# A change to a kernel

A Trainium2 kernel in raw Bass. Each change is traced through the code before it is run; then its result is given, and at the end why.

## The inputs

From the reference program:

~~~python
D_MODEL = 1024
BATCH = 1
SEQ = 256
DEPTH = 1
N_META = 16
EPS = 1e-5
SSD_HEAD_DIM = 64
SSD_WIDTH = D_MODEL
SSD_HEADS = SSD_WIDTH // SSD_HEAD_DIM
SSD_GROUPS = 2
SSD_STATE = 128
SSD_CONV = 4
SSD_CHUNK = 128
GLA_HEADS = 4
GLA_K_WIDTH = D_MODEL // 2
GLA_V_WIDTH = D_MODEL
GLA_KEY_DIM = GLA_K_WIDTH // GLA_HEADS
GLA_VAL_DIM = GLA_V_WIDTH // GLA_HEADS
GLA_RANK = 16
GLA_TAU = 16.0
GLA_CHUNK = 16
MIX_WIDTH = SSD_WIDTH + GLA_V_WIDTH
XBC_WIDTH = SSD_WIDTH + 2 * SSD_GROUPS * SSD_STATE
IN_WIDTH = SSD_WIDTH + XBC_WIDTH + SSD_HEADS + 2 * GLA_K_WIDTH + 2 * GLA_V_WIDTH + GLA_RANK
N_EXPERTS = 32
TOP_K = 4
D_FF = D_MODEL
SWIGLU_LIMIT = 7.0
SWIGLU_ALPHA = 1.702
MOE_BLOCK = 256
kernel_name = "hymba_ssd_gla_moe_block"
_drawn_inputs = setup_inputs
def setup_inputs(seed: int = 0) -> dict:
    key = jax.random.key(seed)
    ks = jax.random.split(key, 24)
    f32 = jnp.float32
    nrm = lambda k, shape, scale: jax.random.normal(k, shape, f32) * scale
    dt = jnp.exp(jax.random.uniform(ks[6], (DEPTH, SSD_HEADS), f32)
                 * (math.log(0.1) - math.log(1e-3)) + math.log(1e-3))
    return {
        'x': nrm(ks[0], (BATCH, SEQ, D_MODEL), 1.0),
        'meta_tokens': nrm(ks[1], (N_META, D_MODEL), 1.0),
        'mix_norm_w': 1.0 + nrm(ks[2], (DEPTH, D_MODEL), 0.02),
        'w_in': nrm(ks[3], (DEPTH, D_MODEL, IN_WIDTH), D_MODEL ** -0.5),
        'conv_w': nrm(ks[4], (DEPTH, SSD_CONV, XBC_WIDTH), SSD_CONV ** -0.5),
        'conv_b': nrm(ks[5], (DEPTH, XBC_WIDTH), 0.01),
        'dt_bias': dt + jnp.log(-jnp.expm1(-dt)),
        'a_log': jnp.log(jax.random.uniform(ks[7], (DEPTH, SSD_HEADS), f32, 1.0, 16.0)),
        'd_skip': 1.0 + nrm(ks[8], (DEPTH, SSD_HEADS), 0.1),
        'ssd_norm_w': 1.0 + nrm(ks[9], (DEPTH, SSD_WIDTH), 0.02),
        'w_decay_up': nrm(ks[10], (DEPTH, GLA_RANK, GLA_K_WIDTH), GLA_RANK ** -0.5),
        'b_decay': nrm(ks[11], (DEPTH, GLA_K_WIDTH), 0.01),
        'gla_norm_w': 1.0 + nrm(ks[12], (DEPTH, GLA_VAL_DIM), 0.02),
        'w_out': nrm(ks[13], (DEPTH, MIX_WIDTH, D_MODEL), MIX_WIDTH ** -0.5),
        'ffn_norm_w': 1.0 + nrm(ks[14], (DEPTH, D_MODEL), 0.02),
        'w_router': nrm(ks[15], (DEPTH, D_MODEL, N_EXPERTS), D_MODEL ** -0.5),
        'b_router': nrm(ks[16], (DEPTH, N_EXPERTS), 0.01),
        'w_gate_up': nrm(ks[17], (DEPTH, N_EXPERTS, D_MODEL, 2 * D_FF), D_MODEL ** -0.5),
        'b_gate_up': nrm(ks[18], (DEPTH, N_EXPERTS, 2 * D_FF), 0.01),
        'w_down': nrm(ks[19], (DEPTH, N_EXPERTS, D_FF, D_MODEL), D_FF ** -0.5),
        'b_down': nrm(ks[20], (DEPTH, N_EXPERTS, D_MODEL), 0.01),
        'final_norm_w': 1.0 + nrm(ks[21], (D_MODEL,), 0.02),
    }
def setup_inputs(seed=0):
    import zlib
    import numpy as np
    out = dict(_drawn_inputs(seed))
    spreads = {}
    factors = {'conv_b': 2.823,
     'b_decay': 5.173,
     'gla_norm_w': 2.747,
     'b_gate_up': 8.0,
     'b_down': 8.0,
     'final_norm_w': 7.57,
     'b_router': 2.935}
    for name, (base, spread) in spreads.items():
        noise = np.random.default_rng([zlib.crc32(name.encode()), seed]).standard_normal(out[name].shape)
        drawn = base * np.exp(spread * noise) if base else spread * noise
        out[name] = jnp.asarray(drawn.astype(out[name].dtype))
    for name, factor in factors.items():
        out[name] = (out[name] * factor).astype(out[name].dtype)
    return out
~~~

## The kernel

This version passes the check below. Parts that the changes do not touch are left out, as marked.

~~~python
from contextlib import ExitStack
import concourse.bass as bass
from concourse import mybir
F32 = mybir.dt.float32
F32R = mybir.dt.float32r
BF16 = mybir.dt.bfloat16
I32 = mybir.dt.int32
U32 = mybir.dt.uint32
ALU = mybir.AluOpType
ACT = mybir.ActivationFunctionType
AX_X = mybir.AxisListType.X
P = 128
D = 1024
KC = D // P
META = 16
SEQ = 256
T = META + SEQ
EPS = 1e-5
# ... lines 19 to 28 left out
GH = 4
CH = 16
NCH = T // CH
TAU = 16.0
NE = 32
TOPK = 4
LIMIT = 7.0
ALPHA = 1.702
# ... lines 37 to 43 stand in the diff
PACK = 416
PANELS = [XBC0 + D, XBC0, XBC0 + 512, Q0, K0, V0, V0 + 512, 0, 512, G0, G0 + 512]
NP = len(PANELS)
MIX_FILLS = NP + 4
FIRST = 8
NPJ = FIRST + 4 * NP
OWNER = "R" * 6 + "V" + "A" + "V" * 12 + "V" * 8 + "A" * 8 + "A" * 16
# ... lines 51 to 57 stand in the diff
def hybrid_moe_kernel(nc, x, meta, mix_w, w_in, conv_w, conv_b, dt_bias, a_log, d_skip, ssd_w, w_up,
                      b_decay, gla_w, w_out, ffn_w, w_router, b_router, w_gu, b_gu, w_dn, b_dn, fin_w, out):
    with ExitStack() as ctx:
        def sb(name, shape, dt=F32):
            return ctx.enter_context(nc.sbuf_tensor(name, shape, dt))
        def sem(name):
            return ctx.enter_context(nc.semaphore(name))
        def next_address():
            return -(-nc.sbuf_base // 32) * 32
        def over(name, shape, dt, address):
# ... lines 68 to 76 stand in the diff
        slot_no = sb("slot_no", [P, 2, SLOTS])
        par = sb("par", [P, P])
        small = sb("small", [P, 64])
        acsT = sb("acsT", [HEADS, 384])
# ... lines 81 to 90 stand in the diff
        wsm_parts = over("wsm_parts", [P, 2, 368], F32R, c_at)
        reg_v = sb("reg_v", [P, KC * T + P])
        reg_r = sb("reg_r", [P, 3 * D])
        reg_q = sb("reg_q", [P, GH * SEQ])
        reg_a = sb("reg_a", [P, 2 * GH * T])
        reg_s = sb("reg_s", [P, 6 * PACK])
        reg_m = sb("reg_m", [P, 16 * SEQ])
        tmp = sb("tmp", [P, 2, SEQ])
        sq = sb("sq", [P, 2, SEQ])
        par_rows = reg_v[:, 0:P]
        u_raw = reg_a[:, :].rearrange("p (k n) -> p k n", k=KC)
        wsm = reg_s[:, 4 * T:4 * T + 368]
        junk = reg_r[:, 0:D]
        headrow = reg_r[0:HEADS, D:3 * D].rearrange("p (h n) -> p h n", h=HEADS)
        resets = reg_s[:, 0:GH * T]
        dta = reg_m[0:HEADS, 0:4 * T].rearrange("p (a n) -> p a n", a=4)
        wup = reg_m[0:RANK, 4 * T:4 * T + 512]
# ... lines 108 to 114 stand in the diff
        kx = reg_x[:, :].rearrange("p (b h n) -> p b h n", b=2, h=GH)
        mh = uh[:, :, 0:SEQ]
        ml = ul[:, :, 0:SEQ]
        xbc = reg_c[:, 0:12 * T].rearrange("p (c n) -> p c n", c=12)
        vT = reg_v[:, 0:KC * T].rearrange("p (c n) -> p c n", c=KC)
# ... lines 120 to 128 left out
        mixed = reg_m[:, :].rearrange("p (c n) -> p c n", c=16)
# ... lines 130 to 146 left out
        before = tmp[:, 1, 0:P]
# ... lines 148 to 165 left out
        bk = [ctx.enter_context(nc.psum_tensor(f"bank{i}", [P, 512], F32)) for i in range(8)]
# ... lines 167 to 176 left out
        filled = [sem(f"filled{i}") for i in range(RING)]
        used = sem("used")
        consts = sem("consts")
# ... lines 180 to 191 left out
        wh_a = sem("wh_a")
        wl_v = sem("wl_v")
        wl_g = sem("wl_g")
        half_t = sem("half_t")
        mh_a = sem("mh_a")
        ml_g = sem("ml_g")
        wo_t = sem("wo_t")
        par_t = sem("par_t")
        pj_full = sem("pj_full")
        pj_v = sem("pj_v")
        pj_a = sem("pj_a")
# ... lines 203 to 214 left out
        xs_v = sem("xs_v")
# ... lines 216 to 226 left out
        sc_v = sem("sc_v")
        o_t = sem("o_t")
        o_a = sem("o_a")
# ... lines 230 to 235 stand in the diff
        h_v = sem("h_v")
        xn_v = sem("xn_v")
        xt_t = sem("xt_t")
# ... lines 239 to 267 left out
        def panel_halves(n):
            m = n - FIRST
            slot = ring[:, (m // 4) % MRING, :]
            if n < NPJ:
                w = slot.rearrange("p (k c) -> p k c", k=KC)[:, :, (m % 4) * P:(m % 4 + 1) * P]
                return w[:, 0:4, :], w[:, 4:8, :]
            w = slot[:, (m % 4) * D:(m % 4 + 1) * D]
            return w[:, 0:512].rearrange("p (k c) -> p k c", k=4), w[:, 512:D].rearrange("p (k c) -> p k c", k=4)
# ... lines 276 to 282 stand in the diff
        def sweeps(eng, one_sweep, most_ready):
            one_sweep(0)
            eng.wait_ge(table_v, most_ready)
            count = eng.value_load(most[0:1, 0:1])
# ... lines 287 to 293 stand in the diff
        def _(sp):
            sp.dma_start(x_rows, x[0].rearrange("(t p) n -> p t n", p=P)).then_inc(x_in, 16)
            sp.dma_start(meta_rows, meta).then_inc(x_in, 16)
            sp.wait_ge(cleared, 1)
            small_cols = wsm[:, 0:KC * 32].rearrange("p (k n) -> p k n", k=KC)
            sp.dma_start(small_cols[:, :, 0:HEADS],
# ... lines 300 to 302 left out
            sp.wait_ge(par_in, 6 * 16)
            sp.wait_ge(small_in, 4 * 16)
            for f in range(MIX_FILLS):
                if f >= MRING:
                    sp.wait_ge(pj_full, FIRST + 4 * (f - MRING + 1))
                if f < NP:
                    c = PANELS[f]
                    sp.dma_start(ring[:, f % MRING, :].rearrange("p (k n) -> p k n", k=KC),
                                 w_in[0, :, c:c + 512].rearrange("(k p) n -> p k n", p=P)).then_inc(filled[f % MRING], 16)
                else:
                    r = (f - NP) * 512
                    sp.dma_start(ring[:, f % MRING, :].rearrange("p (k n) -> p k n", k=4),
                                 w_out[0, r:r + 512, :].rearrange("(k p) n -> p k n", p=P)).then_inc(filled[f % MRING], 16)
# ... lines 316 to 324 stand in the diff
                            dst = slot.rearrange("p (k n) -> p k n", k=2)
# ... lines 326 to 332 stand in the diff
            sp.wait_ge(stored, 16)
        @block.gpsimd
        def _(pool):
            g = nc.gpsimd
            g.memset(ident[:, :], 0.0).then_inc(consts, 1)
            g.memset(ones[:, :], 1.0).then_inc(consts, 1)
            g.memset(par_rows[:, :], 0.0).then_inc(consts, 1)
            pool.wait_ge(consts, 3)
# ... lines 341 to 348 stand in the diff
                                pattern=[[1, TILES[t][1]]], channel_multiplier=-1).then_inc(consts, 1)
            g.affine_select(out=resets.rearrange("p (c n) -> p c n", n=CH), in_=resets.rearrange("p (c n) -> p c n", n=CH),
                            compare_op=ALU.is_gt, fill=0.0, base=0, pattern=[[0, GH * NCH], [1, CH]],
                            channel_multiplier=0).then_inc(consts, 1)
            g.iota(slot_no[:, :, :], [[0, 2], [1, SLOTS]], base=0, channel_multiplier=0,
                   allow_small_or_imprecise_dtypes=True).then_inc(consts, 1)
# ... lines 355 to 375 stand in the diff
                    if c >= 2:
                        pool.wait_ge(ss_t, c - 1)
                    g.tensor_tensor(sq[:, c % 2, :], mixed[:, c, :], mixed[:, c, :], ALU.mult).then_inc(sq_g, 1)
                if n == ZZ + 1:
                    pool.wait_ge(y_v, 8)
                    g.dma_start(ffnw, ffn_w.broadcast_to([P, D])).then_inc(ffnw_in, 16)
# ... lines 382 to 389 left out
                if GG + 1 <= n < GG + 5:
                    for c in (2 * (n - GG - 1), 2 * (n - GG - 1) + 1):
                        pool.wait_ge(o_a, c + 1)
                        pool.wait_ge(ss_t, c + 7)
                        g.tensor_tensor(sq[:, c % 2, :], mixed[:, 8 + c, :], mixed[:, 8 + c, :], ALU.mult).then_inc(sq_g, 1)
                if n == NPJ:
                    pool.wait_ge(z_v, 16)
                    g.dma_start(wr, w_router[0].rearrange("(k p) n -> p k n", p=P)).then_inc(router_in, 16)
                    g.dma_start(br, b_router.broadcast_to([P, NE])).then_inc(router_in, 16)
# ... lines 399 to 403 left out
                if k >= 0:
                    pool.wait_ge(mh_a, k + 1)
                    if k >= 8:
                        pool.wait_ge(wo_t, k - 7)
                    g.tensor_tensor(ml[:, k % 8, :], mixed[:, k, :], mh[:, k % 8, :].bitcast(F32), ALU.subtract).then_inc(ml_g, 1)
            pool.wait_ge(wo_t, 16)
            g.dma_start(finw, fin_w.unsqueeze(0).broadcast_to([P, D])).then_inc(finw_in, 16)
        @block.tensor
        def _(pe):
            mm = nc.tensor.matmul
            tr = nc.tensor.transpose
            pe.wait_ge(consts, 4)
            pe.wait_ge(par_in, 6 * 16)
            tr(bk[7][:, 0:P], par_rows[:, :], ident[:, :]).then_inc(par_t, 1)
            for n in range(6):
# ... lines 419 to 422 left out
                for j in range(4):
                    c = (4 * (n % 2) + j) * P
                    if t == 0:
                        last = tr(bk[n % 2][:, j * P:j * P + META], meta_rows[:, c:c + P], ident[0:META, 0:META])
                    else:
                        last = tr(bk[n % 2][:, j * P:(j + 1) * P], x_rows[:, t - 1, c:c + P], ident[:, :])
                last.then_inc(pj_full, 1)
# ... lines 430 to 441 stand in the diff
            for n in (6, 7):
                bank_free(n)
                for k in range(KC):
                    c = slice(32 * k + 16 * (n - 6), 32 * k + 16 * (n - 6) + P)
                    last = split_mm(bk[n % 2][:, 0:T], (wsm_parts[:, 0, c], wsm_parts[:, 1, c]), (uh[:, k, :], ul[:, k, :]),
                                    k == 0, k == KC - 1)
                last.then_inc(pj_full, 1)
# ... lines 449 to 453 left out
            def decay_up():
                pe.wait_ge(pj_a, 1)
                pe.wait_ge(small_in, 64)
                for h in range(GH):
                    if h >= 2:
                        pe.wait_ge(dec_v, h - 1)
                    mm(bk[2 + h % 2][:, 0:T], wup[:, h * P:(h + 1) * P], alr, start=True, stop=True).then_inc(dec_t, 1)
# ... lines 461 to 475 left out
            def xs_rows(g):
# ... lines 477 to 480 left out
                if g >= 2:
                    pe.wait_ge(xs_v, g - 1)
# ... lines 483 to 486 left out
            def head_step(s):
                if s < HEADS:
                    if s >= 2:
                        pe.wait_ge(seg_v, 3 * (s - 1))
                    else:
                        pe.wait_ge(dec_v, GH)
                        pe.wait_ge(cols_v, 4)
                    mm(bk[2 + s % 2][:, 0:SEQ], headrow[:, s, :], acsT[:, META:T], start=True, stop=True).then_inc(bc_t, 1)
                if s >= 2:
# ... lines 496 to 499 left out
                    if h == 0:
                        pe.wait_ge(xs_v, 6)
# ... lines 502 to 507 left out
            def v_to_rows(g):
                t, half = g // 2, g % 2
                if g == 0:
                    pe.wait_ge(pj_a, freed(VV + 7, "A"))
# ... lines 512 to 518 left out
            def gla_scores(j):
                pe.wait_ge(kx_v, j)
                if j == 1:
                    pe.wait_ge(y_v, 8)
                for h in range(GH):
                    q = qd[:, h, (j - 1) * CH:j * CH]
                    for t in range(3):
                        c0, n, q0 = TILES[t]
                        if (j - 1) * CH >= q0:
                            c = c0 + (j - 1) * CH - q0
                            last = mm(bk[SCB[h]][:, c:c + CH], kx[:, j % 2, h, t * P:(t + 1) * P], q, start=True, stop=True)
                last.then_inc(kx_t, 1)
            def gla_out(i):
                h = i // 2
                pe.wait_ge(sc_v, GH)
                if i == 0:
                    pe.wait_ge(vt_a, 6)
                if i >= 2:
                    pe.wait_ge(o_a, i - 1)
                for t in range(3):
                    cols, q = tile_queries(t)
                    last = mm(bk[2 + i % 2][:, q], v_rows[:, t, i * P:(i + 1) * P], sc[:, h, cols],
                              start=(t == 0), stop=(t == 2), skip_group_check=True)
# ... lines 542 to 555 stand in the diff
                t0 = 0 if n < QQ or KK <= n < ZZ else META
                for half, low in ((0, wl_v), (1, wl_g)):
# ... lines 558 to 565 stand in the diff
                if n == 14:
                    key_columns()
                if n == 18:
                    c_times_b()
                if n in (20, 21):
                    for g in range(3 * (n - 20), 3 * (n - 19)):
                        xs_rows(g)
                for s in HEAD_STEPS.get(n, ()):
# ... lines 574 to 581 stand in the diff
                    gla_out(i)
                if n in (GG, GG + 1):
                    sum_squares(6 + n - GG)
# ... lines 585 to 593 stand in the diff
                    cols = slice(half * 512, (half + 1) * 512)
                    for t in range(2):
# ... lines 596 to 603 stand in the diff
                t, half = i // 2, i % 2
                pe.wait_ge(xn_v, t + 1)
                for j in range(4):
                    c = (4 * half + j) * P
                    last = tr(bk[i][:, j * P:(j + 1) * P], xn[:, t, c:c + P], ident[:, :])
# ... lines 609 to 624 left out
            tr(bk[3][0:NE, P:2 * P], gates[:, 1, 0:NE], ident[:, :]).then_inc(rank_t, 1)
# ... lines 626 to 642 left out
            def sweep(p):
                if isinstance(p, int):
                    pe.wait_ge(part_a, 3)
                gather(p * (NE + 1) + 1)
# ... lines 647 to 654 stand in the diff
                            for up in range(2):
                                for half in range(2):
                                    last = mm(bk[up][half * SLOTS:(half + 1) * SLOTS, :], xg[:, k, :],
                                              w[:, kk, up * D + half * 512:up * D + (half + 1) * 512],
                                              start=(k == 0), stop=False, skip_group_check=True)
                        last.then_inc(used, 1)
# ... lines 661 to 674 left out
                    for j in range(4):
                        last = tr(bk[3][:, j * P:(j + 1) * P], actS[:, j * P:(j + 1) * P], ident[:, :])
                    last.then_inc(at_t, 1)
# ... lines 678 to 685 stand in the diff
                                last = mm(bk[2][half * SLOTS:(half + 1) * SLOTS, :], actT[:, j, i - 4, :],
                                          w[:, j, half * 512:(half + 1) * 512],
                                          start=(i == 4 and j == 0), stop=(i == 5 and j == 3), skip_group_check=True)
                        last.then_inc(used if i == 4 else yd_t, 1)
                    pe.wait_ge(ys_a, e + (p * NE + 1))
                    for t in range(2):
                        for half in range(2):
# ... lines 693 to 695 left out
                            if t == half == 0:
                                last.then_inc(used, 1)
# ... lines 698 to 700 left out
        def _(act):
            a = nc.scalar
            def copy(out, in_):
                return a.activation(out, in_, ACT.Copy)
            act.wait_ge(consts, 3)
            r = 0
            for src, n in ((mix_w.rearrange("a (c p) -> (a c) p", p=P), 8),
# ... lines 708 to 712 left out
                act.dma_start(par_rows[r:r + n, :], src).then_inc(par_in, 16)
# ... lines 714 to 725 left out
            a.activation(ssx[:, 3:6], ssx[:, 3:6], ACT.Sqrt).then_inc(ssx_a, 1)
            act.wait_ge(small_in, 64)
            a.activation(small[0:HEADS, 2:3], small[0:HEADS, 1:2], ACT.Exp).then_inc(sp_a, 1)
            for n in range(6):
# ... lines 730 to 732 left out
                copy(uh[:, 4 * (n % 2):4 * (n % 2) + 4, c:c + w], u_raw[:, 4 * (n % 2):4 * (n % 2) + 4, c:c + w]).then_inc(high_a, 1)
                if n == 1:
                    act.wait_ge(wsm_in, 32)
                    copy(wsm_parts[:, 0, :], wsm).then_inc(wsm_a, 1)
            def high_halves(n):
                m = n - FIRST
# ... lines 739 to 752 stand in the diff
            copy(alr, bk[1][0:RANK, 0:T]).then_inc(pj_a, 1)
            high_halves(FIRST + 2)
            act.wait_ge(sp_v, 1)
# ... lines 756 to 758 left out
            for n in range(FIRST + 3, FIRST + 7):
                high_halves(n)
            act.wait_ge(dec_v, 5)
# ... lines 762 to 783 stand in the diff
                for s in HEAD_STEPS.get(n, ()):
                    if s < HEADS:
                        act.wait_ge(seg_v, 3 * (s + 1))
                        a.activation(seg[:, s % 2, :], seg[:, s % 2, :], ACT.Exp).then_inc(exp_a, 1)
                if n >= ZZ:
                    act.wait_ge(pj_full, n + 1)
                    if n >= ZZ + 2:
                        act.wait_ge(z_v, n - ZZ - 1)
                    a.activation(tmp[:, n % 2, :], bk[n % 2][:, 0:SEQ], ACT.Silu).then_inc(pj_a, 1)
                if ZZ <= n < ZZ + 6:
                    g = n - ZZ
                    act.wait_ge(vt_t, g + 1)
                    copy(v_rows[:, g // 2, (g % 2) * 512:(g % 2 + 1) * 512], bk[5][:, :]).then_inc(vt_a, 1)
                for i in OT_STEPS.get(n, ()):
# ... lines 798 to 812 stand in the diff
                a.activation(spare, x_rows[:, t, :], ACT.Square, accum_out=ssx[:, t:t + 1]).then_inc(ssx_a, 1)
                act.wait_ge(ssx_a, 5 + t)
            act.wait_ge(ssx_v, 2)
            a.activation(ssx[:, 2:4], ssx[:, 2:4], ACT.Sqrt).then_inc(ssx_a, 1)
# ... lines 817 to 820 left out
            copy(parts[:, 0, :, :], xn).then_inc(part_a, 1)
            act.wait_ge(part_v, 1)
            copy(parts[:, 1, :, :], xn).then_inc(part_a, 1)
            act.wait_ge(part_v, 2)
            copy(parts[:, 2, :, :], xn).then_inc(part_a, 1)
# ... lines 826 to 828 left out
            def sweep(p):
                act.wait_ge(gath_t, p * (NE + 1) + 1)
                copy(xg, bk[3][:, :].rearrange("p (k s) -> p k s", k=KC)).then_inc(xg_a, 1)
                with act.Fori(0, NE) as e:
# ... lines 833 to 835 left out
                    copy(gT, bk[2][:, 0:2 * P]).then_inc(gt_a, 1)
                    act.wait_ge(gath_t, e + (p * (NE + 1) + 2))
                    copy(xg, bk[3][:, :].rearrange("p (k s) -> p k s", k=KC)).then_inc(xg_a, 1)
                    act.wait_ge(yd_t, e + (p * NE + 1))
                    copy(yS, bk[2][:, :]).then_inc(ys_a, 1)
# ... lines 841 to 846 left out
            a.activation(ssx[:, 2:4], ssx[:, 2:4], ACT.Sqrt).then_inc(fin_a, 1)
        @block.vector
        def _(dve):
            v = nc.vector
            links = [0]
            def link(ins):
                links[0] += 1
                ins.then_inc(v_link, 1)
                dve.wait_ge(v_link, links[0])
# ... lines 856 to 864 left out
            v.tensor_scalar(ssx[:, 3:6], ssx[:, 0:3], 1.0 / D, EPS, ALU.mult, ALU.add).then_inc(ssx_v, 1)
            dve.wait_ge(ssx_a, 4)
            link(v.reciprocal(ssx[:, 3:6], ssx[:, 3:6]))
            v.tensor_scalar(meta_rows, meta_rows, ssx[0:META, 3:4], None, ALU.mult).then_inc(x_norm, 1)
            for t in range(2):
                v.tensor_scalar(x_rows[:, t, :], x_rows[:, t, :], ssx[:, 4 + t:5 + t], None, ALU.mult).then_inc(x_norm, 1)
# ... lines 871 to 876 stand in the diff
                dve.wait_ge(high_a, n + 1)
# ... lines 878 to 887 stand in the diff
                w = META if t == 0 else P
                c = 0 if t == 0 else META + (t - 1) * P
                dve.wait_ge(pj_full, n + 1)
                v.tensor_tensor(u_raw[:, k0:k0 + 4, c:c + w], bk[n % 2][:, :].rearrange("p (k n) -> p k n", k=4)[:, :, 0:w],
                                par[:, k0:k0 + 4].unsqueeze(2).broadcast_to([P, 4, w]), ALU.mult).then_inc(raw_v, 1)
                if n >= 1:
                    low_u(n - 1)
                if n == 2:
                    dve.wait_ge(wsm_a, 1)
                    v.tensor_tensor(wsm_parts[:, 1, :], wsm, wsm_parts[:, 0, :].bitcast(F32), ALU.subtract).then_inc(wsm_v, 1)
# ... lines 898 to 900 left out
            dve.wait_ge(pj_full, 7)
            dve.wait_ge(small_in, 64)
            v.tensor_scalar(dta[:, 0, :], bk[0][0:HEADS, 0:T], small[0:HEADS, 0:1], None, ALU.add).then_inc(pj_v, 1)
            dve.wait_ge(pj_v, 1)
            v.scalar_tensor_tensor(dta[:, 1, :], dta[:, 0, :], -1.0, dta[:, 0, :], ALU.mult, ALU.max).then_inc(sp_v, 1)
            dve.wait_ge(par_t, 2)
            link(v.tensor_copy(par[:, 82:90], bk[7][:, P:P + 8]))
            def conv(n):
# ... lines 909 to 911 left out
                dve.wait_ge(pj_full, n + 1)
# ... lines 913 to 917 left out
                v.scalar_tensor_tensor(o[:, 3:], bank[:, 0:T - 3], par[:, 8 + c:9 + c], o[:, 3:],
                                       ALU.mult, ALU.add).then_inc(pj_v, 1)
                dve.wait_ge(pj_v, freed(n, "V"))
# ... lines 921 to 931 left out
            v.scalar_tensor_tensor(dtT[:, 0:T], dta[:, 0, :], 0.0, dta[:, 3, :], ALU.max, ALU.add).then_inc(cols_v, 1)
# ... lines 933 to 936 left out
            v.tensor_tensor_scan(acsT[:, 0:T], dta[:, 1, :], dta[:, 0, :], 0.0, ALU.mult, ALU.add).then_inc(cols_v, 1)
            conv(12)
            for h in range(GH):
                dve.wait_ge(dec_t, h + 1)
                v.tensor_scalar(ga[:, h * T:(h + 1) * T], bk[2 + h % 2][:, 0:T], par[:, 76 + h:77 + h], None, ALU.add).then_inc(dec_v, 1)
            dve.wait_ge(dec_v, 4)
            v.scalar_tensor_tensor(gb, ga, -1.0, ga, ALU.mult, ALU.max).then_inc(dec_v, 1)
            conv(13)
            dve.wait_ge(dec_a, 2)
            dve.wait_ge(consts, ALL_CONSTS)
            v.scalar_tensor_tensor(gc, ga, 0.0, gb, ALU.min, ALU.subtract).then_inc(dec_v, 1)
            dve.wait_ge(dec_v, 6)
            v.tensor_tensor_scan(ga, resets, gc, 0.0, ALU.mult, ALU.add).then_inc(dec_v, 1)
# ... lines 950 to 958 left out
            v.tensor_tensor(g_chunks, ends.unsqueeze(2).broadcast_to([P, GH * NCH, CH]), g_chunks, ALU.subtract).then_inc(dec_v, 1)
            for n in (16, 17, 18):
                conv(n)
            for g in range(2):
# ... lines 963 to 968 stand in the diff
                v.tensor_tensor(dtx[:, t, half * 512:(half + 1) * 512].rearrange("p (h n) -> p h n", h=8),
                                bk[4 + g % 2][:, :].rearrange("p (h n) -> p h n", h=8),
                                keycols[:, 3 + t, 8 * half:8 * half + 8].unsqueeze(2).broadcast_to([P, 8, HD]),
                                ALU.mult).then_inc(xs_v, 1)
            def head_step(s):
                if s < HEADS:
# ... lines 975 to 979 left out
                    for t in range(3):
                        cols, q = tile_queries(t)
                        v.scalar_tensor_tensor(seg[:, s % 2, cols], bk[2 + s % 2][:, q], keycols[:, t, s:s + 1],
                                               minmask[:, cols], ALU.subtract, ALU.min).then_inc(seg_v, 1)
                if 1 <= s <= HEADS:
# ... lines 985 to 988 left out
                    v.tensor_tensor(hm[:, h % 2, :], seg[:, h % 2, :], cb[:, h // 8, :], ALU.mult).then_inc(m_v, 1)
                if s >= 2 and s % 2:
                    c = (s - 3) // 2
                    dve.wait_ge(y_t, 2 * c + 2)
                    v.scalar_tensor_tensor(mixed[:, c, :], xbc[:, c, META:], par[:, 82 + c:83 + c],
                                           bk[6 + c % 2][:, 0:SEQ], ALU.mult, ALU.add).then_inc(y_v, 1)
            def decayed_keys(j):
# ... lines 996 to 998 left out
                if j >= 2:
                    dve.wait_ge(kx_v, j - 1)
                    n = CH * (j - 1)
                    v.tensor_tensor(kx[:, b, :, 0:n], kx[:, 1 - b, :, 0:n],
                                    dec[:, :, j - 1:j].broadcast_to([P, GH, n]), ALU.mult)
# ... lines 1004 to 1010 stand in the diff
                    dve.wait_ge(dec_a, 6)
                    v.scalar_tensor_tensor(qd[:, h, :], bk[n % 2][:, 0:SEQ], float(P) ** -0.5, gb[:, h * T + META:(h + 1) * T],
                                           ALU.mult, ALU.mult).then_inc(pj_v, 1)
                if KK <= n < VV:
                    h = n - KK
                    dve.wait_ge(pj_full, n + 1)
                    v.tensor_tensor(gc[:, h * T:(h + 1) * T], bk[n % 2][:, 0:T], gc[:, h * T:(h + 1) * T], ALU.mult)
                    v.tensor_tensor(ga[:, h * T:(h + 1) * T], bk[n % 2][:, 0:T], ga[:, h * T:(h + 1) * T], ALU.mult).then_inc(pj_v, 1)
# ... lines 1019 to 1021 left out
                for s in HEAD_STEPS.get(n, ()):
                    head_step(s)
# ... lines 1024 to 1042 stand in the diff
                    dve.wait_ge(sq_g, 9 + c)
                    v.scalar_tensor_tensor(mixed[:, 8 + c, :], mixed[:, 8 + c, :], par[:, 80 + c % 2:81 + c % 2],
# ... lines 1045 to 1066 stand in the diff
            dve.wait_ge(wo_t, 16)
            dve.wait_ge(x_again, 16)
            for t in range(2):
# ... lines 1070 to 1073 left out
            v.tensor_scalar(ssx[:, 2:4], ssx[:, 0:2], 1.0 / D, EPS, ALU.mult, ALU.add).then_inc(ssx_v, 1)
# ... lines 1075 to 1077 left out
            for t in range(2):
                v.scalar_tensor_tensor(xn[:, t, :], x_rows[:, t, :], ssx[:, 2 + t:3 + t], ffnw, ALU.mult, ALU.mult).then_inc(xn_v, 1)
            dve.wait_ge(xt_t, 4)
            dve.wait_ge(xn_v, 2)
            for i in range(2):
                dve.wait_ge(part_a, i + 1)
                v.tensor_tensor(xn, xn, parts[:, i, :, :], ALU.subtract).then_inc(part_v, 1)
# ... lines 1085 to 1091 left out
            v.tensor_scalar(ssx[:, 4:6], m8[:, :, 0], -1.0, None, ALU.mult).then_inc(top_v, 1)
# ... lines 1093 to 1122 left out
            v.tensor_copy(gatesT[:, :], bk[3][0:NE, 0:SEQ]).then_inc(table_v, 1)
# ... lines 1124 to 1127 left out
            def sweep(p):
# ... lines 1129 to 1135 left out
                with dve.Fori(0, NE) as e:
                    dve.wait_ge(gu_t, e + (p * NE + 1))
                    v.tensor_copy(esel, ident[:, bass.ds(e, 1)].broadcast_to([P, SLOTS])).then_inc(esel_v, 1)
# ... lines 1139 to 1149 left out
                    v.scalar_tensor_tensor(upS, upS, 1.0, gateS, ALU.add, ALU.mult).then_inc(clip_v, 1)
                    dve.wait_ge(clip_v, e * 3 + (p * NE * 3 + 3))
                    dve.wait_ge(sig_a, e + (p * NE + 1))
                    v.tensor_tensor(actS, upS, sigS, ALU.mult).then_inc(act_v, 1)
# ... lines 1154 to 1163 left out
            v.tensor_scalar(ssx[:, 2:4], ssx[:, 0:2], 1.0 / D, EPS, ALU.mult, ALU.add).then_inc(fin_v, 1)
# ... lines 1165 to 1167 left out
            for t in range(2):
                v.scalar_tensor_tensor(xn[:, t, :], x_rows[:, t, :], ssx[:, 2 + t:3 + t], finw, ALU.mult, ALU.mult).then_inc(fin_v, 1)
# ... lines 1170 to 1191 left out
~~~

## The check

Each version is built for the chip and then run in the instruction-level simulator with its race detector on. The run must end, and the outputs must be finite and agree with the reference within bounds. A version can fail by a data race, a semaphore race, a deadlock, NaN or inf, wrong values, a read of memory that it has not written, or a refusal by the build. The simulator fills memory that was never written with NaN and refuses most reads of bytes that still belong to an earlier tile.

## Change 1, to the kernel above

~~~diff
--- before.py
+++ after.py
@@ -37,7 +37,8 @@
 SLOTS = 64
 SWEEPS = SEQ // SLOTS
 RING = 6
-MRING = RING - 1
+MRING = RING - 2
+SPLITS = 3
 SLOT = 4096
 CAUSAL = 1e30
 TILES = [(0, 256, 0), (256, 144, 112), (400, 16, 240)]
@@ -51,7 +52,8 @@
 B_C, XS, QQ, KK, VV, ZZ, GG = 8, 12, 20, 24, 28, 36, 44
 HEAD_STEPS = {n: [n - 21] for n in range(21, 33)}
 HEAD_STEPS.update({33: [12, 13], 34: [14, 15], 35: [16, 17]})
-GLA_STEPS = {36 + i: range(1 + 4 * i, 5 + 4 * i) for i in range(4)}
+GLA_STEPS = {37 + i: range(1 + 4 * i, 5 + 4 * i) for i in range(4)}
+RSTD_AT = ((2, 0), (2, 1), (3, 0), (3, 1), (0, 0), (0, 1))
 OT_STEPS = {41: [0, 1], 42: [2, 3, 4], 43: [5, 6, 7]}
 def freed(n, owner):
     return OWNER[:n + 1].count(owner)
@@ -68,9 +70,10 @@
             return nc.alloc_sbuf_tensor_at(name, shape, dt, offset=address)
         ring = sb("ring", [P, MRING, SLOT])
         split_at = next_address()
-        wh = sb("wh", [P, 2, D], F32R)
-        wl = sb("wl", [P, 2, D], F32R)
-        last_slot = over("last_slot", [P, SLOT], F32, split_at)
+        wh = sb("wh", [P, SPLITS, D], F32R)
+        wl = sb("wl", [P, SPLITS, D], F32R)
+        ul = sb("ul", [P, KC, T], F32R)
+        last_slots = over("last_slots", [P, 2, SLOT], F32, split_at)
         ident = sb("ident", [P, P])
         ones = sb("ones", [P, P])
         minmask = sb("minmask", [P, PACK])
@@ -81,10 +84,12 @@
         keycols = sb("keycols", [P, 6, HEADS])
         dec = sb("dec", [P, GH, NCH])
         ssx = sb("ssx", [P, 8])
+        one_col = sb("one_col", [P, 2 * GH - 1])
+        one_row = sb("one_row", [GH, GH, P])
+        rstd = sb("rstd", [GH, 2, SEQ])
         reg_x = sb("reg_x", [P, 3 * D])
         u_at = next_address()
         uh = sb("uh", [P, KC, T], F32R)
-        ul = sb("ul", [P, KC, T], F32R)
         xnT = over("xnT", [P, KC, SEQ], F32, u_at)
         c_at = next_address()
         reg_c = sb("reg_c", [P, 12 * T + P])
@@ -108,7 +113,6 @@
         spread = reg_m[0:HEADS, 4 * T + 512:4 * T + 512 + D]
         dtT = reg_q[0:HEADS, 0:384]
         alr = reg_q[0:RANK, 384:384 + T]
-        rstd = reg_s[:, 0:6 * SEQ].rearrange("p (a n) -> p a n", a=6)
         x_rows = reg_x[:, 0:2 * D].rearrange("p (t n) -> p t n", t=2)
         meta_rows = reg_x[0:META, 2 * D:3 * D]
         dtx = reg_x[:, :].rearrange("p (t n) -> p t n", t=3)
@@ -230,6 +234,8 @@
         z_v = sem("z_v")
         sq_g = sem("sq_g")
         ss_t = sem("ss_t")
+        rec_v = sem("rec_v")
+        rstd_t = sem("rstd_t")
         ms_v = sem("ms_v")
         ms_a = sem("ms_a")
         mix_v = sem("mix_v")
@@ -276,7 +282,10 @@
         def halves(t, b):
             return (t[:, b, 0:512].rearrange("p (k c) -> p k c", k=4), t[:, b, 512:D].rearrange("p (k c) -> p k c", k=4))
         def chunk_slot(i):
-            return (ring[:, (MIX_FILLS + i) % MRING, :], 16 * ((MIX_FILLS + i) // MRING + 1)) if i < MRING else (last_slot[:, :], 16)
+            if i >= MRING:
+                return last_slots[:, i - MRING, :], filled[i], 16
+            f = MIX_FILLS + i
+            return ring[:, f % MRING, :], filled[f % MRING], 16 * (f // MRING + 1)
         def tile_queries(t):
             c0, n, q0 = TILES[t]
             return slice(c0, c0 + n), slice(q0, SEQ)
@@ -287,7 +296,7 @@
             with eng.If(count > SLOTS):
                 with eng.Fori(1, SWEEPS) as p:
                     one_sweep(p)
-        ALL_CONSTS = 12
+        ALL_CONSTS = 14
         MOST = 4
         block = ctx.enter_context(nc.Block())
         @block.sync
@@ -316,9 +325,9 @@
             def sweep(p):
                 with sp.Fori(0, NE) as e:
                     for i in range(RING):
-                        slot, _ = chunk_slot(i)
+                        slot, full, _ = chunk_slot(i)
                         sp.wait_ge(used, e * RING + (p * NE * RING + i + 1))
-                        if i == MRING and isinstance(p, int):
+                        if i >= MRING and isinstance(p, int):
                             sp.wait_ge(wo_t, 16)
                         if i < 4:
                             src = w_gu[0, bass.ds(e, 1), i * 256:(i + 1) * 256, :].rearrange("o (k p) n -> p (o k) n", p=P)
@@ -326,7 +335,7 @@
                         else:
                             src = w_dn[0, bass.ds(e, 1), (i - 4) * 512:(i - 3) * 512, :].rearrange("o (k p) n -> p (o k) n", p=P)
                             dst = slot.rearrange("p (k n) -> p k n", k=4)
-                        sp.dma_start(dst, src).then_inc(filled[i], 16)
+                        sp.dma_start(dst, src).then_inc(full, 16)
             sweeps(sp, sweep, MOST)
             sp.wait_ge(fin_v, 4)
             sp.dma_start(out[0].rearrange("(t p) n -> p t n", p=P), xn).then_inc(stored, 16)
@@ -341,8 +350,10 @@
             g.affine_select(out=ident[:, :], in_=ident[:, :], compare_op=ALU.not_equal, fill=1.0, base=0,
                             pattern=[[-1, P]], channel_multiplier=1).then_inc(consts, 1)
             g.memset(minmask[:, :], 0.0).then_inc(consts, 1)
+            g.memset(one_col[:, :], 0.0).then_inc(consts, 1)
             g.memset(resets, 1.0).then_inc(consts, 1)
-            pool.wait_ge(consts, 6)
+            pool.wait_ge(consts, 7)
+            g.memset(one_col[:, GH - 1:GH], 1.0).then_inc(consts, 1)
             for t, base in enumerate((META, 0, 0)):
                 cols, _ = tile_queries(t)
                 g.affine_select(out=minmask[:, cols], in_=minmask[:, cols], compare_op=ALU.is_ge, fill=-CAUSAL, base=base,
@@ -355,21 +366,15 @@
             g.iota(expert_no[:, :], [[1, NE]], base=0, channel_multiplier=0,
                    allow_small_or_imprecise_dtypes=True).then_inc(consts, 1)
             def low_half(n):
-                b = n % 2
+                b = n % SPLITS
                 pool.wait_ge(wh_a, 2 * (n - FIRST) + 2)
-                if n - 2 >= FIRST:
-                    pool.wait_ge(pj_full, n - 1)
+                if FIRST + SPLITS <= n < NPJ + SPLITS:
+                    pool.wait_ge(pj_full, n - SPLITS + 1)
+                if n >= NPJ + SPLITS:
+                    pool.wait_ge(wo_t, n - NPJ - SPLITS + 1)
                 g.tensor_tensor(halves(wl, b)[1], panel_halves(n)[1], halves(wh, b)[1].bitcast(F32), ALU.subtract).then_inc(wl_g, 1)
             for n in range(FIRST, NPJ + 16):
-                if n < NPJ:
-                    low_half(n)
-                else:
-                    pool.wait_ge(wh_a, 2 * (n - FIRST) + 2)
-                    if n - 2 < NPJ:
-                        pool.wait_ge(pj_full, n - 1)
-                    else:
-                        pool.wait_ge(wo_t, n - 1 - NPJ)
-                    g.tensor_tensor(halves(wl, n % 2)[1], panel_halves(n)[1], halves(wh, n % 2)[1].bitcast(F32), ALU.subtract).then_inc(wl_g, 1)
+                low_half(n)
                 c = n - ZZ - 1
                 if 0 <= c < 8:
                     pool.wait_ge(z_v, c + 1)
@@ -430,12 +435,10 @@
             def bank_free(n):
                 owner = OWNER[n - 2]
                 pe.wait_ge({"R": raw_v, "V": pj_v, "A": pj_a}[owner], freed(n - 2, owner))
-            def split_mm(o, w_parts, u_parts, first, final, at_start=None):
+            def split_mm(o, w_parts, u_parts, first, final, marks=()):
                 (w0, w1), (u0, u1) = w_parts, u_parts
-                ins = mm(o, w0, u0, start=first, stop=False)
-                if at_start:
-                    ins.then_inc(at_start, 1)
-                mm(o, w0, u1, start=False, stop=False)
+                for ins, mark in zip((mm(o, w0, u0, start=first, stop=False), mm(o, w0, u1, start=False, stop=False)), marks):
+                    ins.then_inc(mark, 1)
                 return mm(o, w1, u0, start=False, stop=final)
             pe.wait_ge(low_v, 6)
             pe.wait_ge(wsm_v, 1)
@@ -542,14 +545,20 @@
                 last.then_inc(o_t, 1)
             def sum_squares(c):
                 pe.wait_ge(sq_g, c + 1)
-                if c < 8:
-                    if c == 0:
-                        pe.wait_ge(xs_v, 6)
-                    o, first, final = bk[4][:, (c // 4) * SEQ:(c // 4 + 1) * SEQ], c % 4 == 0, c % 4 == 3
-                else:
-                    h = (c - 8) // 2
-                    o, first, final = bk[6 + h // 2][:, (h % 2) * SEQ:(h % 2 + 1) * SEQ], c % 2 == 0, c % 2 == 1
-                mm(o, ones[:, :], sq[:, c % 2, :], start=first, stop=final).then_inc(ss_t, 1)
+                if c == 0:
+                    pe.wait_ge(xs_v, 6)
+                    pe.wait_ge(consts, ALL_CONSTS)
+                row, b = (c // 4, 4) if c < 8 else ((c - 8) // 2, 6)
+                mm(bk[b][0:GH, 0:SEQ], one_col[:, GH - 1 - row:2 * GH - 1 - row], sq[:, c % 2, :],
+                   start=(c % 8 == 0), stop=(c % 8 == 7)).then_inc(ss_t, 1)
+            def spread_rstd():
+                pe.wait_ge(o_a, 8)
+                bank_free(NPJ)
+                for i, (b, half) in enumerate(RSTD_AT):
+                    kind, row = (0, i) if i < 2 else (1, i - 2)
+                    pe.wait_ge(rec_v, kind + 1)
+                    mm(bk[b][:, half * SEQ:(half + 1) * SEQ], one_row[:, row, :], rstd[:, kind, :],
+                       start=True, stop=True).then_inc(rstd_t, 1)
             for n in range(FIRST, NPJ):
                 m = n - FIRST
                 bank_free(n)
@@ -558,8 +567,10 @@
                     pe.wait_ge(low, m + 1)
                     for k in range(4):
                         u = 4 * half + k
-                        last = split_mm(bk[n % 2][:, 0:T - t0], (halves(wh, n % 2)[half][:, k, :], halves(wl, n % 2)[half][:, k, :]),
+                        last = split_mm(bk[n % 2][:, 0:T - t0], (halves(wh, n % SPLITS)[half][:, k, :], halves(wl, n % SPLITS)[half][:, k, :]),
                                         (uh[:, u, t0:], ul[:, u, t0:]), u == 0, u == KC - 1)
+                        if k % 2 and n in GLA_STEPS:
+                            gla_scores(GLA_STEPS[n][2 * half + k // 2])
                     last.then_inc((half_t, pj_full)[half], 1)
                 if n == 12:
                     decay_up()
@@ -574,8 +585,6 @@
                     head_step(s)
                 if ZZ <= n < ZZ + 6:
                     v_to_rows(n - ZZ)
-                for j in GLA_STEPS.get(n, ()):
-                    gla_scores(j)
                 if ZZ + 2 <= n < ZZ + 8:
                     sum_squares(n - ZZ - 2)
                 for i in OT_STEPS.get(n, ()):
@@ -585,9 +594,10 @@
                 if GG + 2 <= n < GG + 6:
                     sum_squares(8 + 2 * (n - GG - 2))
                     sum_squares(9 + 2 * (n - GG - 2))
+            spread_rstd()
             for k in range(16):
                 n = NPJ + k
-                b = n % 2
+                b = n % SPLITS
                 pe.wait_ge(ml_g, k + 1)
                 for half, low in ((0, wl_v), (1, wl_g)):
                     pe.wait_ge(low, n - FIRST + 1)
@@ -596,8 +606,8 @@
                         toks = slice(t * P, (t + 1) * P)
                         last = split_mm(bk[4 + 2 * t + half][:, :], (mh[:, k % 8, toks], ml[:, k % 8, toks]),
                                         (wh[:, b, cols], wl[:, b, cols]), k == 0, k == 15,
-                                        used if (k, half, t) == (15, 1, 1) else None)
-                        if half and t == 0 and k in (0, 3, 7, 11, 15):
+                                        (used, used) if (k, half, t) == (15, 1, 1) else ())
+                        if half and t == 0 and k in (3, 7, 11, 15):
                             last.then_inc(used, 1)
                     last.then_inc((half_t, wo_t)[half], 1)
             for i in range(4):
@@ -647,8 +657,8 @@
                 with pe.Fori(0, NE) as e:
                     pe.wait_ge(xg_a, e + (p * (NE + 1) + 1))
                     for i in range(4):
-                        slot, first_fill = chunk_slot(i)
-                        pe.wait_ge(filled[i], e * 16 + (p * NE * 16 + first_fill))
+                        slot, full, first_fill = chunk_slot(i)
+                        pe.wait_ge(full, e * 16 + (p * NE * 16 + first_fill))
                         w = slot.rearrange("p (k n) -> p k n", k=2)
                         for kk in range(2):
                             k = 2 * i + kk
@@ -678,8 +688,8 @@
                     pe.wait_ge(at_v, e + (p * NE + 1))
                     pe.wait_ge(gt_a, e + (p * NE + 1))
                     for i in range(4, 6):
-                        slot, first_fill = chunk_slot(i)
-                        pe.wait_ge(filled[i], e * 16 + (p * NE * 16 + first_fill))
+                        slot, full, first_fill = chunk_slot(i)
+                        pe.wait_ge(full, e * 16 + (p * NE * 16 + first_fill))
                         w = slot.rearrange("p (k n) -> p k n", k=4)
                         for j in range(4):
                             for half in range(2):
@@ -739,14 +749,14 @@
                 if m % 4 == 0:
                     act.wait_ge(filled[m // 4 % MRING], 16 * (m // 4 // MRING + 1))
                 for half in range(2):
-                    if m >= 2:
+                    if m >= SPLITS:
                         if half == 0:
-                            act.wait_ge(half_t, m - 1)
-                        elif n - 2 < NPJ:
-                            act.wait_ge(pj_full, n - 1)
+                            act.wait_ge(half_t, m - SPLITS + 1)
+                        elif n - SPLITS < NPJ:
+                            act.wait_ge(pj_full, n - SPLITS + 1)
                         else:
-                            act.wait_ge(wo_t, n - 1 - NPJ)
-                    copy(halves(wh, n % 2)[half], panel_halves(n)[half]).then_inc(wh_a, 1)
+                            act.wait_ge(wo_t, n - SPLITS - NPJ + 1)
+                    copy(halves(wh, n % SPLITS)[half], panel_halves(n)[half]).then_inc(wh_a, 1)
             high_halves(FIRST)
             high_halves(FIRST + 1)
             act.wait_ge(pj_full, 8)
@@ -762,22 +772,24 @@
             a.activation(gb, gb, ACT.Exp, scale=-1.0).then_inc(dec_a, 1)
             act.wait_ge(dec_a, 1)
             a.activation(gb, gb, ACT.Ln, bias=1.0).then_inc(dec_a, 1)
+            high_halves(FIRST + 7)
             act.wait_ge(dec_v, 7)
             a.activation(gb, ga, ACT.Exp, scale=1.0 / TAU).then_inc(dec_a, 1)
             a.activation(gc, ga, ACT.Exp, scale=-1.0 / TAU).then_inc(dec_a, 1)
-            high_halves(FIRST + 7)
             high_halves(FIRST + 8)
+            high_halves(FIRST + 9)
             act.wait_ge(dec_v, 9)
             a.activation(ga, ga, ACT.Exp, scale=1.0 / TAU).then_inc(dec_a, 1)
             a.activation(dec[:, :, :], dec[:, :, :], ACT.Exp, scale=1.0 / TAU).then_inc(dec_a, 1)
             for i in range(12):
-                if i in (4, 6, 8, 10):
-                    high_halves(FIRST + 9 + (i - 4) // 2)
+                if i in (4, 7, 10):
+                    high_halves(FIRST + 9 + (i - 1) // 3)
                 c = (8 + i) % 12
                 act.wait_ge(conv_v, i + 1)
                 a.activation(xbc[:, c, :], xbc[:, c, :], ACT.Silu).then_inc(silu_a, 1)
+            high_halves(QQ + 1)
             for n in range(QQ, NPJ):
-                high_halves(n + 1)
+                high_halves(n + 2)
                 if VV <= n < ZZ:
                     act.wait_ge(pj_full, n + 1)
                     copy(vT[:, n - VV, :], bk[n % 2][:, 0:T]).then_inc(pj_a, 1)
@@ -798,15 +810,16 @@
                     act.wait_ge(o_t, i + 1)
                     copy(mixed[:, 8 + i, :], bk[2 + i % 2][:, 0:SEQ]).then_inc(o_a, 1)
                 if n == GG + 5:
-                    act.wait_ge(ms_v, 3)
-                    a.activation(rstd, rstd, ACT.Sqrt).then_inc(ms_a, 1)
+                    for i in range(2):
+                        act.wait_ge(ms_v, i + 1)
+                        a.activation(rstd[:, i, :], rstd[:, i, :], ACT.Sqrt).then_inc(ms_a, 1)
             for k in range(16):
                 act.wait_ge(mix_v, k + 1)
                 if k >= 8:
                     act.wait_ge(wo_t, k - 7)
                 copy(mh[:, k % 8, :], mixed[:, k, :]).then_inc(mh_a, 1)
-                if k < 15:
-                    high_halves(NPJ + k + 1)
+                if k < 14:
+                    high_halves(NPJ + k + 2)
             spare = reg_m[:, 8 * SEQ:8 * SEQ + D]
             act.wait_ge(h_v, 4)
             for t in range(2):
@@ -871,6 +884,7 @@
             dve.wait_ge(consts, 4)
             v.tensor_copy(spread.rearrange("p (h n) -> p h n", h=HEADS),
                           ident[0:HEADS, 0:HEADS].unsqueeze(2).broadcast_to([HEADS, HEADS, HD]))
+            v.tensor_copy(one_row[:, :, :], ident[0:GH, 0:GH].unsqueeze(2).broadcast_to([GH, GH, P]))
             v.tensor_copy(headrow[:, :, :], ident[0:HEADS, 0:HEADS].unsqueeze(2).broadcast_to([HEADS, HEADS, P])).then_inc(cols_v, 1)
             def low_u(n):
                 k0, c, w = 4 * (n % 2), 0 if n < 2 else META + (n // 2 - 1) * P, META if n < 2 else P
@@ -878,10 +892,10 @@
                 v.tensor_tensor(ul[:, k0:k0 + 4, c:c + w], u_raw[:, k0:k0 + 4, c:c + w],
                                 uh[:, k0:k0 + 4, c:c + w].bitcast(F32), ALU.subtract).then_inc(low_v, 1)
             def low_half(n):
-                m, b = n - FIRST, n % 2
+                m, b = n - FIRST, n % SPLITS
                 dve.wait_ge(wh_a, 2 * m + 1)
-                if m >= 2:
-                    dve.wait_ge(half_t, m - 1)
+                if m >= SPLITS:
+                    dve.wait_ge(half_t, m - SPLITS + 1)
                 v.tensor_tensor(halves(wl, b)[0], panel_halves(n)[0], halves(wh, b)[0].bitcast(F32), ALU.subtract).then_inc(wl_v, 1)
             for n in range(6):
                 t, k0 = n // 2, 4 * (n % 2)
@@ -963,6 +977,7 @@
                 dve.wait_ge(cb_t, g + 1)
                 v.tensor_copy(cb[:, g, :], bk[4 + g][:, 0:PACK]).then_inc(cb_v, 1)
             conv(19)
+            low_half(QQ + 1)
             def xs_rows(g):
                 t, half = g // 2, g % 2
                 dve.wait_ge(xs_t, g + 1)
@@ -1004,7 +1019,7 @@
                 v.tensor_copy(kx[:, b, :, CH * (j - 1):CH * j], by_head(ga)[:, :, CH * (j - 1):CH * j])
                 v.tensor_copy(kx[:, b, :, CH * j:CH * (j + 1)], by_head(gc)[:, :, CH * j:CH * (j + 1)]).then_inc(kx_v, 1)
             for n in range(QQ, NPJ):
-                low_half(n + 1)
+                low_half(n + 2)
                 if QQ <= n < KK:
                     h = n - QQ
                     dve.wait_ge(pj_full, n + 1)
@@ -1024,19 +1039,23 @@
                 if n == ZZ:
                     dve.wait_ge(y_t, HEADS)
                     link(v.memset(reg_x[:, :], 0.0))
-                if ZZ <= n < GG:
-                    c = n - ZZ
-                    dve.wait_ge(pj_a, freed(n, "A"))
-                    v.tensor_tensor(mixed[:, c, :], mixed[:, c, :], tmp[:, n % 2, :], ALU.mult).then_inc(z_v, 1)
                 for j in GLA_STEPS.get(n, ()):
                     decayed_keys(j)
                 if n == 40:
                     dve.wait_ge(kx_t, NCH - 1)
                     for h, b in enumerate((2, 3, 6, 7)):
                         v.scalar_tensor_tensor(sc[:, h, :], minmask[:, :], 0.0, bk[b][:, 0:PACK], ALU.is_ge, ALU.mult).then_inc(sc_v, 1)
+                if ZZ <= n < GG:
+                    c = n - ZZ
+                    dve.wait_ge(pj_a, freed(n, "A"))
+                    v.tensor_tensor(mixed[:, c, :], mixed[:, c, :], tmp[:, n % 2, :], ALU.mult).then_inc(z_v, 1)
                 if n == 42:
                     dve.wait_ge(vt_t, 6)
                     v.memset(bgu, 0.0).then_inc(zeroed, 1)
+                if n == GG + 6:
+                    for i in range(2):
+                        dve.wait_ge(ms_a, i + 1)
+                        v.reciprocal(rstd[:, i, :], rstd[:, i, :]).then_inc(rec_v, 1)
                 if n >= GG:
                     c = n - GG
                     dve.wait_ge(pj_a, freed(n, "A"))
@@ -1045,22 +1064,23 @@
                                            tmp[:, n % 2, :], ALU.mult, ALU.mult).then_inc(z_v, 1)
                 if n == GG + 5:
                     dve.wait_ge(ss_t, 16)
-                    for i, (b, width) in enumerate(((4, 512), (6, 256), (7, 256))):
-                        v.tensor_scalar(rstd[:, 2 * i:2 * i + 2, :].rearrange("p a n -> p (a n)"), bk[b][:, :], 1.0 / width, EPS,
+                    for i, (b, width) in enumerate(((4, 512), (6, 256))):
+                        v.tensor_scalar(rstd[:, i, :], bk[b][0:GH, 0:SEQ], 1.0 / width, EPS,
                                         ALU.mult, ALU.add).then_inc(ms_v, 1)
-            dve.wait_ge(ms_a, 1)
-            link(v.reciprocal(rstd, rstd))
             for c in range(16):
+                i = c // 4 if c < 8 else c // 2 - 2
+                b, half = RSTD_AT[i]
+                dve.wait_ge(rstd_t, (i | 1) + 1)
+                r = bk[b][:, half * SEQ:(half + 1) * SEQ]
                 if c < 8:
-                    v.scalar_tensor_tensor(mixed[:, c, :], mixed[:, c, :], par[:, 68 + c:69 + c], rstd[:, c // 4, :],
+                    v.scalar_tensor_tensor(mixed[:, c, :], mixed[:, c, :], par[:, 68 + c:69 + c], r,
                                            ALU.mult, ALU.mult).then_inc(mix_v, 1)
                 else:
                     if c == 8:
                         dve.wait_ge(z_v, 16)
-                    v.tensor_tensor(mixed[:, c, :], mixed[:, c, :], rstd[:, c // 2 - 2, :], ALU.mult).then_inc(mix_v, 1)
+                    v.tensor_tensor(mixed[:, c, :], mixed[:, c, :], r, ALU.mult).then_inc(mix_v, 1)
                 if c >= 2:
-                    low_half(NPJ + c - 1)
-            low_half(NPJ + 15)
+                    low_half(NPJ + c)
             dve.wait_ge(ss_t, 16)
             v.memset(rank[:, :, :], -1.0)
             link(v.memset(gates[:, :, :], 0.0))
~~~

### Trace

**Step 1, the hunks.**
- `MRING` goes from 5 to 4, and `SPLITS = 3`. `GLA_STEPS` moves to n = 37..40. `RSTD_AT` names halves of banks 2, 3 and 0.
- SBUF: `wh` and `wl` get three buffers, `ul` moves beside them, and `last_slots` (two slots) overlays all three. `one_col`, `one_row` and a 4-partition `rstd` are new.
- Semaphores `rec_v` and `rstd_t` are new. `chunk_slot` also returns a semaphore. `ALL_CONSTS` becomes 14.
- SP: the sweep waits `wo_t` for chunks 4 and 5.
- Pool: `one_col` memsets, and one `low_half` for every n.
- PE: `split_mm` marks, `sum_squares` into 4 rows, `spread_rstd`, scores inside the panel, `used` marks.
- ACT and DVE: splits run two panels ahead, square roots and reciprocals come in two pieces, the z product moves after the keys, and `rstd` is read from PSUM.

**Step 2, the overlay and space.** `last_slots` is 2·4096·4 = 32768 bytes. Under it lie `wh` 12288, `wl` 12288 and `ul` 8·272·4 = 8704, in all 33280, so `ident` is not reached. `xnT` needs 2048 floats and `uh` alone has 2176. The ring gives back 16 KiB; wh/wl take 8 KiB and the small tiles about 4 KiB, so the total falls. Views of `ul` in the left-out lines, if any, cannot be checked.

**Step 3, does a chunk land on a live slot?** `MIX_FILLS` = 15. Chunks 0..3 have f = 15..18, slots 3, 0, 1, 2. Fills 11..14 (k = 0..3, 4..7, 8..11, 12..15) lie in those same slots. `used` rises at k = 3, 7, 11, 15, after PE waited `wl_v` and `wl_g` for that panel, which follow both `wh_a` copies; all three readers are finished. Chunks 4 and 5 need `used` 5 and 6, the two marks at (15,1,1), and `wo_t` 16, after which `wh`, `wl` and `ml` have no reader. In `split_mm` the tuple is built before `zip`, so both matmuls issue with `marks=()`.

**Step 4, fill counts.** Slot 3 has had fills 3, 7, 11 = 48, and chunk 0 waits 16·(15//4+1) = 64. Slot 0 has had 0, 4, 8, 12 = 64, and chunk 1 waits 80; slots 1 and 2 likewise. `filled[4]` and `filled[5]` start at 0 and wait 16. Mix fill f = 14 waits `pj_full` 8+4·11 = 52 = NPJ, which the last panel gives.

**Step 5, triple-buffer reuse.** `high_halves(n)` half 0 waits `half_t` m−2, panel n−3's first half; half 1 waits `pj_full` n−2, the same panel finished. From n = 55 it is `wo_t` n−54, so k = 0 frees buffer 55 % 3 = 52 % 3. Pool's bounds agree: n = 54 waits `pj_full` 52, n = 55 waits `wo_t` 1. DVE uses `half_t` m−2. Every index matches PE's `n % SPLITS`.

**Step 6, is every panel split once, without a cycle?** ACT: 8..14, 15, 16, 17, then 18, 19, 20 at i = 4, 7, 10, then 21, 22..53 in the loop, 54..67 at k = 0..13. DVE: `low_half(21)` after conv(19), 22..53, then 54..67 at c = 2..15; what `conv` splits is left out, but the added 21 fits its ending at 20.

Early stretch: high(17) needs panel 14, which needs conv(12) and, if conv(n) splits n+1, conv(13); neither needs `dec_v` 9. High(20) follows silu 9, conv(17); it needs panel 17. High(21) needs conv(19) and panel 18. In the loop high(n+2) needs panel n−1, the same panel that the old high(n+1) needed. In the output loop ACT at k waits `wo_t` k, PE's k−1, whose `mh` copy and splits were issued earlier. No cycle.

**Step 7, scores inside panels.** For n = 37, after k = 1, 3 of each half come j = 1..4. Each waits `kx_v` j from DVE iteration 37. Can DVE be held by that very panel? Its `low_half(39)` needs `half_t` 29, panel 36. Then `decayed_keys` runs; the z product that needs panel 37 now stands after them, which is what prevents a cycle.

Panel 40's second half needs `wl_g` for 40: Pool must pass c = 2, needing `z_v` 3 (DVE iteration 38) and `ss_t` 1 (PE's tail of 38). Both are earlier. DVE then waits `kx_t` 16, given in panel 40, before `sc`. `gla_out` at 41 waits `sc_v`, so banks 2, 3, 6, 7 are read before reuse. The panel's accumulation sits in bank 0 or 1, so the scores' start flags, which by the Trainium skill's PSUM page clear only their own bank, do not harm it.

**Step 8, constants.** Pool increments: 3 memsets, ident 4, minmask 5, one_col 6, resets 7, the one 8, three masks 11, resets 12, two iotas 14. The write of column 3 follows a wait of 7, and PE waits 14 before `one_col`.

**Step 9, sums of squares.** The slice starts at 3−row, so the 1 lies at output row `row`. Bank 4 starts at c = 0 and stops at 7; bank 6 at 8 and 15. No printed matmul writes bank 4 during n = 38..45 or bank 6 during 46..49. Rows 2 and 3 of the first kind are 0, giving about 316 after the reciprocal, finite, later multiplied by 0. Widths 512 and 256 fit four and two chunks.

**Step 10, rstd.** DVE writes kind i after `ss_t` 16 (PE's tail of 49); ACT waits `ms_v` i+1; DVE at 50 waits `ms_a` i+1; PE waits `rec_v`. `one_row` has no increment, but later DVE instructions carry `rec_v`, and the VectorE page states that the next op waits until the pipe is empty, so its copy is finished.

Output is one_row[:, row]ᵀ·rstd, that row on 128 partitions. Banks 2 and 3 are free by `o_a` 8; bank 0 by `bank_free(52)`, silu of 50. DVE waits (i|1)+1 = 2, 4, 6, so both halves of a bank are written before it reads; no same-bank collision. Each product has one PSUM input, which the PSUM page allows. The transposes into banks 0..3 wait `xn_v`, later in DVE's order.

**Step 11, removed waits.** `ms_a` 1 and the linked reciprocal go; their work is covered by step 10, and `links` counts itself. `wo` writes banks 4..7: 4 and 6 were read before `rec_v`, 5 before `vt_a` 6, 7 before `sc_v`.

**Step 12, weighing.** No printed line shows a fault. The riskiest new access is the two-slot overlay of `wh`, `wl` and `ul`, closed by `if i >= MRING and isinstance(p, int): sp.wait_ge(wo_t, 16)`; next are the scores inside panels, closed by moving the z product. The remaining doubt lies in left-out aliases and waits. The forecast is that the version passes.

Verdict before the run: it passes the check (chance of passing: 83 in 100).

### Result

The version passed the check.

## Why change 1 passed

A near version failed with a data race:

~~~text
PsumBankConflict: PSUM bank conflict (core 0): DVE READ(bank2) and the earlier PE WRITE(bank2) both use PSUM bank 2, partitions 0-31, and nothing orders them: the earlier instruction is PE instruction #1411 and engine DVE is only synchronized with PE instructions through #1410.
Prior Instruction I-2217 :  PE Matmult wait:S[rec_v]>=1 out=[dt.float32@bank2_set+256:[[512, 128], [1, 256]]] in=[dt.float32@rstd_set:[[512, 4], [1, 256]], dt.float32@one_row_set+128:[[512, 4], [1, 128]]] start_tensor_calc=True stop_tensor_calc=True tile_size=(32, 128) tile_position=(0, 0)  update:S[rstd_t]++1
[cut]
~~~

From that version to this one:

~~~diff
--- before.py
+++ after.py
@@ -1071,5 +1071,5 @@
                 i = c // 4 if c < 8 else c // 2 - 2
                 b, half = RSTD_AT[i]
-                dve.wait_ge(rstd_t, i + 1)
+                dve.wait_ge(rstd_t, (i | 1) + 1)
                 r = bk[b][:, half * SEQ:(half + 1) * SEQ]
                 if c < 8:
~~~

The spread values now stay in PSUM. `RSTD_AT` puts two 256-column results in one bank, and the norm multiplies read them there with `r = bk[b][:, half * SEQ:(half + 1) * SEQ]`. Different columns do not separate the engines: the Trainium skill's PSUM page counts TensorE and VectorE on one bank and quadrant as a collision even at disjoint columns.

The line that keeps it right is `dve.wait_ge(rstd_t, (i | 1) + 1)`. For i = 0..5 it waits 2, 2, 4, 4, 6, 6, so both writes of banks 2, 3 and 0 have ended before the first read of each.

The near version had `i + 1`. At c = 0 the DVE waited for 1 and could read columns 0..255 of bank 2 while PE wrote columns 256..511. The message names that second write: output at bank2 + 256, `rec_v` >= 1, PE instruction #1411, with DVE synchronized only through #1410. The DVE reader's line is cut; it is likely the multiply at c = 0. The rule comes from the page and the message.

On a chip. No chip run of this version is shown, and a pass in the simulator leaves that open.

The trace in hindsight. The forecast was right. Step 10 decided it: "DVE waits (i|1)+1 = 2, 4, 6, so both halves of a bank are written before it reads" is the line by which the near version differs.

Step 10 also has false words, "the next op waits until the pipe is empty", as the reason for "so its copy is finished". The VectorE page calls that drain a start-to-start gap, not a data-visibility fence, and says that an op not held starts earlier. What the code offers is that PE waits for `rec_v`, raised by DVE instructions far behind the `one_row` copy.

The other counts hold when recomputed: 33280 against 32768 bytes, 14 constants, `used` 5 and 6, panels 8 to 67. Steps 2 and 6 left aliases and `conv` splits to unprinted lines; the pass closes both for the simulator.

To carry over. When a change lets VectorE read results in PSUM and packs two matmul outputs into one bank, check that the wait before the first read covers every write to that bank and quadrant that nothing orders after the read, not only the columns read.
